# A change to a kernel

A Trainium2 kernel in raw Bass. Each change is traced through the code before it is run; then its result is given, and at the end why.

## The inputs

From the reference program:

~~~python
D_MODEL = 1024
BATCH = 1
SEQ = 1024
DEPTH = 2
DEC_BATCH = 8
DEC_SEQ = 1
PAST_LEN = 1024
PAGE_SIZE = 128
N_A_LAYERS = DEPTH // 2
N_B_LAYERS = DEPTH - N_A_LAYERS
A_HEAD = 64
A_HEADS = D_MODEL // A_HEAD
DECAY_LORA = 64
AAA_LORA = 64
GATE_LORA = 160
GN_EPS = 64e-5
B_HEAD = 64
B_HEADS = D_MODEL // (2 * B_HEAD)
ATTN_SCALE = B_HEAD ** -0.5
Q_BLOCK = 128
SUBLN_EPS = 1e-5
NEG = -1e30
D_FF = 4 * D_MODEL
LN_EPS = 1e-5
DN_ALPHA = (2 * DEPTH) ** 0.25
DN_BETA = (8 * DEPTH) ** -0.25
kernel_name = 'yoco_rwkv7_diffattn_decode_step'
~~~

## The kernel

This version passes the check below. Parts that the changes do not touch are left out, as marked.

~~~python
from contextlib import ExitStack
import math
from typing import NamedTuple
import concourse.bass as bass
from concourse import mybir
F32 = mybir.dt.float32
F32R = mybir.dt.float32r
I32 = mybir.dt.int32
ALU = mybir.AluOpType
ACT = mybir.ActivationFunctionType
AX = mybir.AxisListType
P = 128
D = 1024
KC = D // P
SEQ = 1024
NS = 8
T = SEQ + NS
NG = 3
G = T // NG
# ... lines 20 to 22 left out
GN_EPS = 64e-5
# ... lines 24 to 32 left out
V_W0, V_A0, V_KK, V_KA, V_RK, V_GNG, V_GNB = range(28, 35)
NM = 14
M_SHM, M_SCM, M_GTM, M_SHF, M_SCF, M_GTF = range(6)
M_KVSH, M_KVSC = 12, 13
S_R, S_K, S_V, S_LW, S_A, S_G, S_MIX = range(1, 8)
C_LEVEL = 0
C_UPPER = 7 * P
C_BLOCK = C_UPPER + 2 * P
# ... lines 41 to 44 left out
class Machine:
    def __init__(self, nc, io, ctx):
        self.nc, self.io = nc, io
        def sb(name, shape, dt=F32):
            return ctx.enter_context(nc.sbuf_tensor(name, shape, dt))
        self.ident = sb("ident", [P, P])
        self.mean = sb("mean_matrix", [P, P])
        self.eps = sb("eps", [P, 1])
        self.mods = sb("mods", [P, NM, KC, 1 + NS])
        self.cT = sb("c_cols", [P, KC, 1 + NS])
        self.vecs = sb("vecs", [P, NV * KC])
        self.acc6 = ctx.enter_context(nc.psum_tensor("acc", [P, 2, NG, 512], F32))
# ... lines 57 to 62 stand in the diff
        self.xt = nc.dram_tensor("scratch_x", (KC, P, T), F32, kind="Internal").ap()
        self.srows = nc.dram_tensor("scratch_sample_rows", (6, NS, D), F32, kind="Internal").ap()
        self.yrows = nc.dram_tensor("scratch_sample_y", (NS, D), F32, kind="Internal").ap()
        self.scr = nc.dram_tensor("scratch_mix", (8, KC, P, T), F32, kind="Internal").ap()
    def phase_sem(self, name):
        self.phase_sems.append(self.nc.alloc_semaphore(name=f"{name}_{self.phases}" if name in self.sem_names else name))
        self.sem_names.add(name)
        return self.phase_sems[-1]
    def end_phase(self):
        self.nc.clear_and_free_semaphores(self.phase_sems)
        self.nc.all_engine_barrier()
        self.phase_sems = []
        self.phases += 1
# ... lines 76 to 79 left out
def slab_of(w, mo, width=P):
    return w[:, mo * P:mo * P + width].rearrange("(k p) n -> p k n", p=P)
def setup_phase(m):
    nc, io = m.nc, m.io
    with ExitStack() as ctx:
        def sb(name, shape, dt=F32):
            return ctx.enter_context(nc.sbuf_tensor(name, shape, dt))
        def sem(name):
            return m.phase_sem(name)
        rows = sb("vec_rows", [P, 3, P])
# ... lines 90 to 93 left out
        NB = 4
# ... lines 95 to 101 left out
        block = ctx.enter_context(nc.Block())
# ... lines 103 to 132 left out
        def _(pool):
            nc.gpsimd.memset(m.mean[:], 1.0 / D)
            nc.gpsimd.memset(m.eps[:], LN_EPS)
            nc.gpsimd.memset(m.ident[:], 0.0).then_inc(ident0, 1)
            pool.wait_ge(ident0, 1)
            nc.gpsimd.affine_select(out=m.ident[:], in_=m.ident[:], compare_op=ALU.not_equal, fill=1.0, base=0,
                                    pattern=[[-1, P]], channel_multiplier=1).then_inc(ident1, 1)
        @block.scalar
        def _(act):
            act.wait_ge(c_in, 32)
            nc.scalar.activation(cexp[:], crow[:], ACT.Exp, scale=-1.0).then_inc(cexped, 1)
            for u in range(NU):
                act.wait_ge(ada_mm, u + 1)
                if u >= 2:
                    act.wait_ge(mod_t, u - 1)
                nc.scalar.activation(mrow[:, u % 2, :], m.acc[0][0:1 + NS, u % 3, :], ACT.Copy).then_inc(row_in, 1)
# ... lines 149 to 210 left out
    nc, io = m.nc, m.io
    with ExitStack() as ctx:
        def sb(name, shape, dt=F32):
            return ctx.enter_context(nc.sbuf_tensor(name, shape, dt))
# ... lines 215 to 220 left out
        stage = sb("x_cols", [P, 2, T])
        lastrows = sb("last_rows", [1 + NS, D])
        x_in = [sem(f"x_in{i}") for i in range(KC)]
        xs_in, turned, staged, h_done, xt_out = sem("xs_in"), sem("x_turned"), sem("x_staged"), sem("h_done"), [sem("xt_out0"), sem("xt_out1")]
        sh_t, sh_in, hs_done = sem("shift_turned"), sem("shift_in"), sem("h_sample_done")
        rows_t, rows_in, rows_out = sem("last_turned"), sem("last_in"), sem("last_out")
        block = ctx.enter_context(nc.Block())
# ... lines 228 to 264 left out
        def _(act):
            for c in range(KC):
                act.wait_ge(turned, c + 1)
                if c >= 2:
                    act.wait_ge(xt_out[c % 2], 16 * (c // 2))
                    act.wait_ge(h_done, c - 1)
                nc.scalar.activation(stage[:, c % 2, 0:SEQ].rearrange("p (a n) -> p a n", a=2), m.acc[c % 2][:, 0:2, :],
                                     ACT.Copy)
                nc.scalar.activation(stage[:, c % 2, SEQ:T], m.acc[c % 2][:, 2, 0:NS], ACT.Copy).then_inc(staged, 1)
            act.wait_ge(rows_t, 1)
            nc.scalar.activation(lastrows[:].rearrange("p (a n) -> p a n", a=2), m.acc[0][0:1 + NS, 0:2, :],
                                 ACT.Copy).then_inc(rows_in, 1)
# ... lines 277 to 299 left out
def project_phase(m, h1, shift):
    nc, io = m.nc, m.io
    with ExitStack() as ctx:
        def sb(name, shape, dt=F32):
            return ctx.enter_context(nc.sbuf_tensor(f"proj_{name}", shape, dt))
        sems = {}
        def S(name):
            if name not in sems:
                sems[name] = m.phase_sem(f"proj_{name}")
            return sems[name]
        def need(eng, name, n):
            if n > 0:
                eng.wait_ge(S(name), n)
        NRAW, NW, NB, NX, NOUT = 4, 3, 6, 3, 4
        GP = G - NS
        raw = sb("w_raw", [P, NRAW, KC, P])
        whi, wlo = sb("w_hi", [P, NW, KC, P], F32R), sb("w_lo", [P, NW, KC, P], F32R)
        xh, xl = sb("x_hi", [P, NX, KC, G], F32R), sb("x_lo", [P, NX, KC, G], F32R)
        xx, tmp = sb("xx", [P, KC, G]), sb("mix", [P, KC, G])
        w2wa, w2g, w2t = sb("w2_wa", [P, D]), sb("w2_g", [P, D]), sb("w2_g_tail", [32, D])
        lwa, lg, lt = sb("lora_wa", [P, G]), sb("lora_g", [P, G]), sb("lora_g_tail", [32, G])
        stage = sb("stage", [P, NOUT, 2, G])
        block = ctx.enter_context(nc.Block())
        MIX = {"r": 0, "k": 1, "v": 2, "w": 3, "a": 4, "g": 5, "t": 5}
        ORDER = "rwkagv"
        WIDTH = {"r": P, "k": P, "v": P, "w": 64, "a": P, "g": P, "t": 32}
        ROW = {"r": S_R, "k": S_K, "v": S_V, "wa": S_LW, "gg": S_G}
        jobs, state = [], {"slab": 0, "acc": 0, "unit": 0}
# ... lines 328 to 383 left out
        def _(sp):
            for s in range(NS_):
                need(sp, "lo", s - NRAW + 1)
                for cols, src in weights(slabs[s]):
                    nc.sync.dma_start(raw[:, s % NRAW, :, cols], src).then_inc(S(f"w_in{s % NRAW}"), 16)
# ... lines 389 to 465 left out
                            V.tensor_copy(xh[:, x, k, :], tmp[:, k, :]).then_inc(S("x_hi"), 1)
# ... lines 467 to 474 left out
                        V.tensor_copy(xh[:, x], tmp[:]).then_inc(S("x_hi"), 1)
                        need(dve, "x_hi", KC + use)
                        V.tensor_tensor(xl[:, x], tmp[:], xh[:, x].bitcast(F32), ALU.subtract).then_inc(S("x_mix"), 1)
# ... lines 478 to 525 left out
def scan_phase(m):
    nc, io = m.nc, m.io
    with ExitStack() as ctx:
        def sb(name, shape, dt=F32):
            return ctx.enter_context(nc.sbuf_tensor(name, shape, dt))
        sems = {}
        def S(name):
            if name not in sems:
                sems[name] = m.phase_sem(name)
            return sems[name]
        def need(eng, name, n):
            if n > 0:
                eng.wait_ge(S(name), n)
        L, NQ, HQ = 64, 16, 8
# ... lines 540 to 543 left out
        ones64 = sb("head_ones", [P, P])
# ... lines 545 to 550 left out
        t1, nrm, k2, cum = sb("t1", [P, SEQ]), sb("nrm", [P, SEQ]), sb("k2", [P, SEQ]), sb("cum", [P, SEQ])
# ... lines 552 to 559 left out
        st, stf = sb("st", [P, 2, HQ, L]), sb("st_final", [P, L])
        fac = sb("fac", [P, 2, NQ])
        y, tail = sb("y", [P, 2, NQ, L]), sb("tail", [P, SEQ])
        bonus = sb("bonus", [P, 3, SEQ])
        stat, stat2 = sb("stat", [P, NQ]), sb("stat2", [P, NQ])
        wkv, epst = sb("wkv_out", [L, P]), sb("eps_gn", [P, 1])
# ... lines 566 to 572 left out
        block = ctx.enter_context(nc.Block())
# ... lines 574 to 603 left out
            def load(name, c):
                tile, j = tiles[name]
                nc.sync.dma_start(tile[:], m.scr[j, c, :, 0:SEQ]).then_inc(S("in_" + name), 16)
# ... lines 607 to 646 left out
        def _(pool):
            pool.wait_ge(S("masks_in"), 80)
            need(pool, "consts", 9)
            for u in range(NJ):
                need(pool, "prn", u + 1)
                need(pool, "seed_mm", u)
                nc.gpsimd.tensor_tensor(x0T[:], nT[:, u % 2], over_q(levs[:, 0]), ALU.mult).then_inc(S("xt0"), 1)
                need(pool, "xt0", u + 1)
                nc.gpsimd.tensor_tensor(x0T[:], x0T[:], over_q(eye[:]), ALU.add).then_inc(S("xt1"), 1)
# ... lines 656 to 954 left out
        def _(dve):
# ... lines 956 to 980 left out
                V.tensor_tensor(k2[:], k2[:], k[:], ALU.mult).then_inc(S("k2"), 1)
# ... lines 982 to 995 left out
                V.scalar_tensor_tensor(t1[:], r[:], col(V_RK, c), k2[:], ALU.mult, ALU.mult).then_inc(S("rk"), 1)
# ... lines 997 to 1057 left out
            for n in SLOTS:
# ... lines 1059 to 1066 left out
                for s in range(11):
# ... lines 1068 to 1151 left out
                    if s == 9:
# ... lines 1153 to 1158 left out
                        if inv:
                            need(dve, "mod_t", n + 1)
                            for i in range(3):
                                mod, qt = 2 + (3 * n + i) // 4, (3 * n + i) % 4
                                bias = m.vecs[:, mod * KC + 2 * qt:mod * KC + 2 * qt + 2]
# ... lines 1164 to 1169 left out
                            guard(cp)
# ... lines 1171 to 1249 stand in the diff
            V.reciprocal(t1[:], t1[:]).then_inc(S("guard"), 1)
            dve.wait_ge(S("guard"), 2)
# ... lines 1252 to 1279 stand in the diff
            dve.wait_ge(S("gn"), 2)
            V.tensor_scalar(y[:], y[:], s1[:, 0:1], None, ALU.add).then_inc(S("gn"), 1)
            dve.wait_ge(S("gn"), 3)
# ... lines 1283 to 1325 stand in the diff
    mo: int
    part: int
    use: int
# ... lines 1329 to 1341 stand in the diff
        def need(eng, name, n):
            if n > 0:
                eng.wait_ge(S(name), n)
# ... lines 1345 to 1361 stand in the diff
        row = {"k": S_K, "v": S_V, "q": S_R}
        sc_f, sh_f, gt_f = (6 * layer + i for i in (M_SCF, M_SHF, M_GTF))
        block = ctx.enter_context(nc.Block())
        jobs = []
        def add(kind, g, mo, part, use, first=True, last=True, back=0):
# ... lines 1367 to 1420 left out
        def norms(slot, step, i=0):
# ... lines 1422 to 1429 left out
        def zg(g):
            return z[:, :, g * G:(g + 1) * G]
# ... lines 1432 to 1443 left out
        @block.sync
        def _(sp):
# ... lines 1446 to 1463 stand in the diff
                need(sp, "y_mid", 1)
                nc.sync.dma_start(io["y_prompt"][0, at:at + n, :], mid_rows[0:n]).then_inc(S("mid_out"), 16)
                need(sp, "mid_out", 16)
        @block.gpsimd
        def _(pool):
            for i in range(NJ):
                need(pool, "hi", i + 1)
                need(pool, "mm", i - NW + 1)
                nc.gpsimd.tensor_tensor(wlo[:, i % NW], raw[:, i % NRAW], whi[:, i % NW].bitcast(F32), ALU.subtract).then_inc(S("lo"), 1)
        @block.tensor
        def _(pe):
            T_ = nc.tensor
            def y_rows(g, i):
# ... lines 1477 to 1480 left out
                for k in range(KC):
# ... lines 1482 to 1487 stand in the diff
                        need(pe, "y_rows", 3 * (L - NG))
                    T_.matmul(m.aux[0][:, 0:G], m.mean[:], sums[:], start=True, stop=True).then_inc(S("mean"), 1)
# ... lines 1490 to 1503 left out
                if j.first and j.acc >= NB:
                    need(pe, *freed[j.acc - NB])
                if j.use >= 3 and use_start[j.use] == s:
# ... lines 1507 to 1512 stand in the diff
                        need(pe, "x_mix", k + 1)
                    if j.kind == "down":
                        c = (j.part % 2) * KC + k
# ... lines 1516 to 1543 left out
        def _(act):
            A = nc.scalar.activation
            def high(i):
                act.wait_ge(S(f"w_in{i % NRAW}"), 16 * (i // NRAW + 1))
                need(act, "mm", i - NW + 1)
                A(whi[:, i % NW], raw[:, i % NRAW], ACT.Copy).then_inc(S("hi"), 1)
            high(0)
            for g in range(NG):
                nc.scalar.dma_start(zg(g), m.xt[:, :, g * G:(g + 1) * G].rearrange("c p t -> p c t")).then_inc(S(f"z_in{g}"), 16)
            high(1)
# ... lines 1554 to 1559 stand in the diff
                if s < NJ and jobs[s].kind == "up":
# ... lines 1561 to 1563 left out
                    A(t[:, n % 2, :], bank(jobs[s].acc), ACT.Relu).then_inc(S("taken"), 1)
# ... lines 1565 to 1573 left out
                for L in norms(s, "square"):
                    need(act, "centred", L + 1)
# ... lines 1576 to 1582 stand in the diff
                    A(rstd[:], m.aux[1][:, 0:G], ACT.Sqrt, bias=m.eps[:, 0:1]).then_inc(S("std"), 1)
                for L, half in [(L, 0) for L in norms(s, "affine")] + [(L, 1) for L in norms(s, "affine", 1)]:
# ... lines 1585 to 1640 left out
        def _(dve):
            V = nc.vector
            def split(src, u, n):
                V.tensor_copy(xh[:, u % 2], src).then_inc(S("x_hi"), 1)
                need(dve, "x_hi", n)
                return V.tensor_tensor(xl[:, u % 2], src, xh[:, u % 2].bitcast(F32), ALU.subtract)
            for k in range(KC):
                dve.wait_ge(S(f"mix_in{k}"), 16)
                V.tensor_copy(xh[:, 0, k, :], xm[:, k, :]).then_inc(S("x_hi"), 1)
# ... lines 1650 to 1663 stand in the diff
                        n = sum(1 for i in jobs[0:s] if i.kind == "up")
# ... lines 1665 to 1699 left out
                for L in norms(s, "sum"):
# ... lines 1701 to 1704 left out
                    V.tensor_reduce(sums[:], zg(L % NG).rearrange("p k t -> p t k"), AX.X, ALU.add).then_inc(S("sum"), 1)
                for L in norms(s, "centre"):
                    need(dve, "mean", L + 1)
                    V.tensor_tensor(zg(L % NG), zg(L % NG), m.aux[0][:, 0:G].unsqueeze(1).to_broadcast([P, KC, G]),
# ... lines 1709 to 1715 stand in the diff
                    need(dve, "rstd", L + 1)
                    V.tensor_tensor(zg(L % NG), zg(L % NG), rstd[:].unsqueeze(1).to_broadcast([P, KC, G]), ALU.mult).then_inc(S("scaled"), 1)
# ... lines 1718 to 1733 left out
                for u in mod_uses(s, 1):
                    n = nth_mod(u)
# ... lines 1736 to 1742 stand in the diff
                    need(dve, "squared", TAIL + k + 1)
                    if k == 0:
                        V.tensor_copy(sums[:], sq[:, k, :]).then_inc(S("running"), 1)
# ... lines 1746 to 1750 left out
                    V.tensor_tensor(zt[:, k, :], zt[:, k, :], m.aux[0][:, 0:G], ALU.subtract).then_inc(S("centred"), 1)
# ... lines 1752 to 1760 left out
                    V.tensor_tensor(zt[:, k, :], zt[:, k, :], rstd[:], ALU.mult).then_inc(S("scaled"), 1)
# ... lines 1762 to 1768 stand in the diff
            return ctx.enter_context(nc.sbuf_tensor(f"att_{name}", shape, dt))
        sems = {}
        def S(name):
            if name not in sems:
                sems[name] = m.phase_sem(f"att_{name}")
            return sems[name]
        def need(eng, name, n):
            if n > 0:
                eng.wait_ge(S(name), n)
        NH, NP, NPAGE = KC, 8, 8 * NS
        ORDER = (7, 0, 6, 1, 5, 2, 4, 3)
# ... lines 1780 to 1787 left out
# ... lines 1788 to 1796 stand in the diff
        kp, prod = sb("k_page", [P, NK, D]), sb("k_prod", [P, NR, D])
        qb, vp = sb("q_row_all", [P, 2, D]), sb("v_page", [P, NV, D])
        rows = vp[0:NS, 0:3, :]
# ... lines 1800 to 1804 left out
        half, sign, cm = sb("halves", [P, 2]), sb("sign", [P, 1]), sb("cm", [P, 2])
# ... lines 1806 to 1809 left out
        block = ctx.enter_context(nc.Block())
# ... lines 1811 to 1871 left out
        def _(sp):
# ... lines 1873 to 1907 left out
            for u in range(NU):
# ... lines 1909 to 1926 left out
                if b is not None:
# ... lines 1928 to 1933 stand in the diff
        @block.gpsimd
        def _(pool):
            for u in range(END):
                for j in pages_of(u):
                    b = j // NP
                    pool.wait_ge(S(f"k_in{j % NK}"), 16 * (j // NK + 1))
                    if j % NP == 0:
                        pool.wait_ge(S(f"qb{b % 2}"), 16 * (b // 2 + 1))
                    need(pool, "red", j - NR + 1)
# ... lines 1943 to 1954 stand in the diff
# ... lines 1955 to 2081 left out
        def _(dve):
# ... lines 2083 to 2137 left out
            for u in range(END):
# ... lines 2139 to 2144 left out
                if 1 <= u <= NU:
# ... lines 2146 to 2155 stand in the diff
                    V.reciprocal(rs[:], ss[:]).then_inc(S("rrms"), 1)
                    need(dve, "rrms", h)
# ... lines 2158 to 2198 left out
        def _(act):
# ... lines 2200 to 2232 left out
            def turned(name):
                w, part = name[1], name[2]
# ... lines 2235 to 2238 left out
            def take(w):
                h, i = w // KC, blocks(w) - 1
                need(act, "o_mm", w + 1)
# ... lines 2242 to 2247 stand in the diff
                    head_rows(b, i)
# ... lines 2249 to 2281 left out
            for u in range(END):
# ... lines 2283 to 2290 left out
                if 0 <= w < NU:
# ... lines 2292 to 2299 stand in the diff
                    A(pr[0:GR, :], pr[0:GR, :], ACT.Exp, bias=pmx[0:GR, 0:1], scale=ATTN_SCALE, accum_out=pl[0:GR, 0:1]).then_inc(S("page_exp"), 1)
            for name in ("k_out", "v_out", "mix_out"):
                act.wait_ge(S(name), 16 * NH)
def program(nc, io):
    with ExitStack() as ctx:
# ... lines 2305 to 2307 left out
        with ExitStack() as mix:
# ... lines 2309 to 2311 left out
            m.end_phase()
            project_phase(m, h, shift)
# ... lines 2314 to 2329 stand in the diff
              "k_sample", "v_sample", "wkv_sample", "shift_sample"]
def masks():
# ... lines 2332 to 2350 left out
    arrays, io = {}, {}
# ... lines 2352 to 2355 left out
        io[name] = nc.dram_tensor(f"in_{name}", a.shape, mybir.dt.from_np(a.dtype), kind="ExternalInput").ap()
    for name, shape in zip(_OUT_NAMES, _OUTS):
        io[name] = nc.dram_tensor(f"out_{name}", shape, F32, kind="ExternalOutput").ap()
# ... lines 2359 to 2361 left out
~~~

## The check

Each version is built for the chip and then run in the instruction-level simulator with its race detector on. The run must end, and the outputs must be finite and agree with the reference within bounds. A version can fail by a data race, a semaphore race, a deadlock, NaN or inf, wrong values, a read of memory that it has not written, or a refusal by the build. The simulator fills memory that was never written with NaN and refuses most reads of bytes that still belong to an earlier tile.

## Change 1, to the kernel above

~~~diff
--- before.py
+++ after.py
@@ -57,6 +57,7 @@
         self.acc = [self.acc6[:, i] for i in range(2)]
         self.aux2 = ctx.enter_context(nc.psum_tensor("aux", [P, 2, 512], F32))
         self.aux = [self.aux2[:, i, :] for i in range(2)]
+        self.ahead = {f"w_in{i}": ctx.enter_context(nc.semaphore(f"ahead_w_in{i}")) for i in range(4)}
         self.phase_sems = []
         self.sem_names = set()
         self.phases = 0
@@ -1171,79 +1172,77 @@
             dve.wait_ge(S("mods"), NJ)
             for mod in (2, 4, 5, 7, 8, 10, 11, 13):
                 V.tensor_scalar_add(m.mods[:, mod, :, :], m.mods[:, mod, :, :], 1.0)
-def sample_scan_phase(m):
-    nc, io = m.nc, m.io
-    with ExitStack() as ctx:
-        def sb(name, shape, dt=F32):
-            return ctx.enter_context(nc.sbuf_tensor(name, shape, dt))
-        sems = {}
-        def S(name):
-            if name not in sems:
-                sems[name] = m.phase_sem(name)
-            return sems[name]
-        ones64 = sb("sample_ones", [P, P])
-        cols = sb("sample_in", [P, 6, KC, NS])
-        kf, t1, t2, k2, bs = (sb(f"sample_{x}", [P, KC, NS]) for x in ("kf", "t1", "t2", "k2", "bonus"))
-        smp = sb("sample_pack", [P, KC, 6, NS])
-        smprow = sb("sample_packed_rows", [6 * NS, D])
-        vec = sb("sample_vecs", [P, 6, 64])
-        st = sb("sample_state", [P, 64, 64])
-        tmp = sb("sample_tmp", [P, 64, 64])
-        sa, y, y2 = sb("sample_sa", [P, 64]), sb("sample_y", [P, 64]), sb("sample_y2", [P, 64])
-        s1, s2, eps = sb("sum1", [P, 1]), sb("sum2", [P, 1]), sb("eps_gn_sample", [P, 1])
-        yr = sb("sample_rows", [NS, D])
-        yT = sb("sample_cols", [P, KC, NS])
+class SampleScan:
+    def __init__(self, m, sb, S, pair, stage, relu):
+        self.m, self.nc, self.io, self.S = m, m.nc, m.io, S
+        self.ones64 = sb("ones64", [P, P])
+        self.cols = relu[:].rearrange("p i n -> p (i n)")[:, 0:6 * KC * NS].rearrange("p (i k n) -> p i k n", i=6, k=KC)
+        self.c_k, self.c_a, self.c_lw, self.c_r, self.c_v, self.c_g = (self.cols[:, i] for i in range(6))
+        self.kf, self.t1, self.t2, self.k2, self.bs = (sb(f"sample_{x}", [P, KC, NS]) for x in ("kf", "t1", "t2", "k2", "bonus"))
+        self.yT = sb("sample_cols", [P, KC, NS])
+        flat_pair = pair[:].rearrange("p a k n -> p (a k n)")
+        self.st = flat_pair[:, 0:64 * 64].rearrange("p (i j) -> p i j", i=64)
+        self.vec = flat_pair[:, 64 * 64:64 * 64 + 6 * 64].rearrange("p (i j) -> p i j", i=6)
+        self.smp = flat_pair[:, 64 * 64 + 6 * 64:64 * 64 + 12 * 64].rearrange("p (k i n) -> p k i n", k=KC, i=6)
+        self.tmp = sb("sample_tmp", [P, 32, 64])
+        flat_stage = stage[:].rearrange("p i n -> p (i n)")
+        self.smprow, self.yr = flat_stage[0:6 * NS, 0:D], flat_stage[0:NS, 0:D]
+        self.sa, self.y, self.y2 = sb("sample_sa", [P, 64]), sb("sample_y", [P, 64]), sb("sample_y2", [P, 64])
+        self.s1, self.s2, self.eps = sb("sum1", [P, 1]), sb("sum2", [P, 1]), sb("eps_gn", [P, 1])
+    def over_i(self, n):
+        return self.vec[:, n, :].unsqueeze(1).to_broadcast([P, 32, 64])
+    def over_j(self, t):
+        return t.unsqueeze(2).to_broadcast([P, 32, 64])
+    def per_channel(self, vi):
+        return self.m.vecs[:, vi * KC:(vi + 1) * KC].unsqueeze(2).to_broadcast([P, KC, NS])
+    def load_columns(self, sp):
+        m, nc, S = self.m, self.nc, self.S
+        for i, j in enumerate((S_K, S_A, S_LW, S_R, S_V, S_G)):
+            nc.sync.dma_start(self.cols[:, i], m.scr[j, :, :, SEQ:T].rearrange("c p n -> p c n")).then_inc(S("cols"), 16)
+        nc.sync.dma_start(self.ones64[:], self.io["masks"][:, C_BLOCK:C_BLOCK + P]).then_inc(S("cols"), 16)
+    def load_state(self, sp):
+        sp.wait_ge(self.S("x_mix"), KC + 1)
+        self.nc.sync.dma_start(self.st, self.io["state_wkv"][0].rearrange("b h i j -> (b h) i j")).then_inc(self.S("state_in"), 16)
+    def turn_vectors(self, sp):
+        m, nc, S = self.m, self.nc, self.S
+        sp.wait_ge(S("smprow"), 1)
+        nc.sync.dma_start(m.srows.rearrange("v b n -> (v b) n"), self.smprow).then_inc(S("rows_out"), 16)
+        sp.wait_ge(S("rows_out"), 16)
+        nc.sync.dma_start(self.vec, m.srows.rearrange("v b (h n) -> (b h) v n", n=64)).then_inc(S("vec_in"), 16)
+    def store_state(self, sp):
+        sp.wait_ge(self.S("wkv"), 16)
+        self.nc.sync.dma_start(self.io["wkv_sample"][0].rearrange("b h i j -> (b h) i j"), self.st).then_inc(self.S("state_out"), 16)
+    def turn_rows(self, sp):
+        m, nc, S = self.m, self.nc, self.S
+        sp.wait_ge(S("yn"), 1)
+        nc.sync.dma_start(m.yrows.rearrange("b (h n) -> (b h) n", n=64), self.y2[:]).then_inc(S("y_out"), 16)
+        sp.wait_ge(S("y_out"), 16)
+        nc.sync.dma_start(self.yr, m.yrows).then_inc(S("y_back"), 16)
+    def vector(self, dve, s):
+        V, S, m = self.nc.vector, self.S, self.m
+        kf, t1, t2, k2, bs, smp, vec = self.kf, self.t1, self.t2, self.k2, self.bs, self.smp, self.vec
+        st, tmp, sa, y, y2, s1, s2 = self.st, self.tmp, self.sa, self.y, self.y2, self.s1, self.s2
         r, w, k, v, a, b = range(6)
-        block = ctx.enter_context(nc.Block())
-        c_k, c_a, c_lw, c_r, c_v, c_g = (cols[:, i] for i in range(6))
-        def over_i(n):
-            return vec[:, n, :].unsqueeze(1).to_broadcast([P, 64, 64])
-        def over_j(t):
-            return t.unsqueeze(2).to_broadcast([P, 64, 64])
-        def per_channel(vi):
-            return m.vecs[:, vi * KC:(vi + 1) * KC].unsqueeze(2).to_broadcast([P, KC, NS])
-        def flat(t):
-            return t.rearrange("p c n -> p (c n)")
-        @block.sync
-        def _(sp):
-            for i, j in enumerate((S_K, S_A, S_LW, S_R, S_V, S_G)):
-                nc.sync.dma_start(cols[:, i], m.scr[j, :, :, SEQ:T].rearrange("c p n -> p c n")).then_inc(S("cols"), 16)
-            nc.sync.dma_start(ones64[:], io["masks"][:, C_BLOCK:C_BLOCK + P]).then_inc(S("cols"), 16)
-            nc.sync.dma_start(st[:], io["state_wkv"][0].rearrange("b h i j -> (b h) i j")).then_inc(S("in"), 16)
-            sp.wait_ge(S("smprow"), 1)
-            nc.sync.dma_start(m.srows.rearrange("v b n -> (v b) n"), smprow[:]).then_inc(S("rows_out"), 16)
-            sp.wait_ge(S("rows_out"), 16)
-            nc.sync.dma_start(vec[:], m.srows.rearrange("v b (h n) -> (b h) v n", n=64)).then_inc(S("in"), 16)
-            sp.wait_ge(S("state"), 3)
-            nc.sync.dma_start(io["wkv_sample"][0].rearrange("b h i j -> (b h) i j"), st[:]).then_inc(S("state_out"), 16)
-            sp.wait_ge(S("yn"), 1)
-            nc.sync.dma_start(m.yrows.rearrange("b (h n) -> (b h) n", n=64), y2[:]).then_inc(S("y_out"), 16)
-            sp.wait_ge(S("y_out"), 16)
-            nc.sync.dma_start(yr[:], m.yrows).then_inc(S("y_back"), 16)
-            sp.wait_ge(S("out"), 4)
-            nc.sync.dma_start(m.scr[S_MIX, :, :, SEQ:T].rearrange("c p n -> p c n"), yT[:]).then_inc(S("mixed"), 16)
-            sp.wait_ge(S("mixed"), 16)
-            sp.wait_ge(S("state_out"), 16)
-        @block.vector
-        def _(dve):
-            V = nc.vector
-            V.memset(eps[:], GN_EPS).then_inc(S("eps"), 1)
+        per_channel, over_i, over_j = self.per_channel, self.over_i, self.over_j
+        if s == 1:
+            V.memset(self.eps[:], GN_EPS).then_inc(S("eps"), 1)
             dve.wait_ge(S("cols"), 112)
-            V.tensor_tensor(kf[:], c_k, per_channel(V_KK), ALU.mult).then_inc(S("kf"), 1)
-            V.tensor_tensor(k2[:], c_a, per_channel(V_KA), ALU.mult).then_inc(S("k2"), 1)
+            V.tensor_tensor(kf[:], self.c_k, per_channel(V_KK), ALU.mult).then_inc(S("kf"), 1)
+            V.tensor_tensor(k2[:], self.c_a, per_channel(V_KA), ALU.mult).then_inc(S("k2"), 1)
             dve.wait_ge(S("kf"), 1)
             V.tensor_tensor(t1[:], kf[:], kf[:], ALU.mult).then_inc(S("sq"), 1)
             dve.wait_ge(S("k2"), 1)
             V.tensor_tensor(k2[:], k2[:], per_channel(V_KA), ALU.subtract).then_inc(S("k2"), 1)
             dve.wait_ge(S("k2"), 2)
-            V.scalar_tensor_tensor(k2[:], k2[:], 1.0, c_k, ALU.add, ALU.mult).then_inc(S("k2"), 1)
-            V.tensor_tensor(t2[:], c_r, per_channel(V_RK), ALU.mult).then_inc(S("rk"), 1)
+            V.scalar_tensor_tensor(k2[:], k2[:], 1.0, self.c_k, ALU.add, ALU.mult).then_inc(S("k2"), 1)
+            V.tensor_tensor(t2[:], self.c_r, per_channel(V_RK), ALU.mult).then_inc(S("rk"), 1)
             dve.wait_ge(S("k2"), 3)
             dve.wait_ge(S("rk"), 1)
             V.tensor_tensor(t2[:], t2[:], k2[:], ALU.mult).then_inc(S("rk"), 1)
-            V.tensor_copy(smp[:, :, r, :], c_r)
+            V.tensor_copy(smp[:, :, r, :], self.c_r)
             V.tensor_copy(smp[:, :, k, :], k2[:])
-            V.tensor_copy(smp[:, :, v, :], c_v)
+            V.tensor_copy(smp[:, :, v, :], self.c_v)
+        if s == 3:
             dve.wait_ge(S("nrm"), 1)
             V.tensor_scalar_max(t1[:], t1[:], 1e-12).then_inc(S("guard"), 1)
             dve.wait_ge(S("guard"), 1)
@@ -1252,28 +1251,35 @@
             V.tensor_tensor(kf[:], kf[:], t1[:], ALU.mult).then_inc(S("kf"), 1)
             dve.wait_ge(S("kf"), 2)
             V.tensor_scalar(smp[:, :, a, :], kf[:], -1.0, None, ALU.mult)
-            V.tensor_tensor(smp[:, :, b, :], kf[:], c_a, ALU.mult).then_inc(S("pack"), 1)
+            V.tensor_tensor(smp[:, :, b, :], kf[:], self.c_a, ALU.mult).then_inc(S("pack"), 1)
             dve.wait_ge(S("bn_mm"), 1)
-            V.tensor_tensor(bs[:], m.aux[1][:, 0:KC * NS].rearrange("p (c n) -> p c n", c=KC), c_v, ALU.mult).then_inc(S("bs"), 1)
-            dve.wait_ge(S("in"), 32)
-            V.tensor_tensor(tmp[:], st[:], over_i(a), ALU.mult).then_inc(S("sa"), 1)
-            dve.wait_ge(S("sa"), 1)
-            V.tensor_reduce(sa[:], tmp[:], AX.X, ALU.add).then_inc(S("sa"), 1)
-            V.tensor_tensor(st[:], st[:], over_i(w), ALU.mult).then_inc(S("state"), 1)
-            dve.wait_ge(S("sa"), 2)
-            V.tensor_tensor(tmp[:], over_j(sa[:]), over_i(b), ALU.mult).then_inc(S("ab"), 1)
-            dve.wait_ge(S("ab"), 1)
-            dve.wait_ge(S("state"), 1)
-            V.tensor_tensor(st[:], st[:], tmp[:], ALU.add).then_inc(S("state"), 1)
-            dve.wait_ge(S("state"), 2)
-            V.tensor_tensor(tmp[:], over_j(vec[:, v, :]), over_i(k), ALU.mult).then_inc(S("vk"), 1)
-            dve.wait_ge(S("vk"), 1)
-            V.tensor_tensor(st[:], st[:], tmp[:], ALU.add).then_inc(S("state"), 1)
-            dve.wait_ge(S("state"), 3)
-            V.tensor_tensor(tmp[:], st[:], over_i(r), ALU.mult).then_inc(S("sr"), 1)
-            dve.wait_ge(S("sr"), 1)
-            V.tensor_reduce(y[:], tmp[:], AX.X, ALU.add).then_inc(S("y"), 1)
-            dve.wait_ge(S("y"), 1)
+            V.tensor_tensor(bs[:], m.aux[1][:, 0:KC * NS].rearrange("p (c n) -> p c n", c=KC), self.c_v, ALU.mult).then_inc(S("bs"), 1)
+        if s == 5:
+            dve.wait_ge(S("vec_in"), 16)
+            dve.wait_ge(S("state_in"), 16)
+        for step in {5: range(0, 4), 6: range(4, 9), 7: range(9, 11), 8: range(11, 15), 9: range(15, 18)}.get(s, ()):
+            half, op = step // 9, step % 9
+            part, rows = st[:, 32 * half:32 * half + 32], slice(32 * half, 32 * half + 32)
+            if step:
+                dve.wait_ge(S("wkv"), step)
+            if op == 0:
+                V.tensor_tensor(tmp[:], part, over_i(a), ALU.mult).then_inc(S("wkv"), 1)
+            if op == 1:
+                V.tensor_reduce(sa[:, rows], tmp[:], AX.X, ALU.add).then_inc(S("wkv"), 1)
+            if op == 2:
+                V.tensor_tensor(part, part, over_i(w), ALU.mult).then_inc(S("wkv"), 1)
+            if op == 3:
+                V.tensor_tensor(tmp[:], over_j(sa[:, rows]), over_i(b), ALU.mult).then_inc(S("wkv"), 1)
+            if op == 5:
+                V.tensor_tensor(tmp[:], over_j(vec[:, v, rows]), over_i(k), ALU.mult).then_inc(S("wkv"), 1)
+            if op in (4, 6):
+                V.tensor_tensor(part, part, tmp[:], ALU.add).then_inc(S("wkv"), 1)
+            if op == 7:
+                V.tensor_tensor(tmp[:], part, over_i(r), ALU.mult).then_inc(S("wkv"), 1)
+            if op == 8:
+                V.tensor_reduce(y[:, rows], tmp[:], AX.X, ALU.add).then_inc(S("wkv"), 1)
+        if s == 10:
+            dve.wait_ge(S("wkv"), 18)
             V.tensor_reduce(s1[:], y[:], AX.X, ALU.add).then_inc(S("gn"), 1)
             dve.wait_ge(S("gn"), 1)
             V.tensor_scalar(s1[:], s1[:], -1.0 / 64, None, ALU.mult).then_inc(S("gn"), 1)
@@ -1283,43 +1289,66 @@
             V.tensor_tensor(y2[:], y[:], y[:], ALU.mult).then_inc(S("gn"), 1)
             dve.wait_ge(S("gn"), 4)
             V.tensor_reduce(s2[:], y2[:], AX.X, ALU.add).then_inc(S("gn"), 1)
-            dve.wait_ge(S("std"), 1)
+        if s == 12:
+            dve.wait_ge(S("std_gn"), 1)
             V.reciprocal(s1[:], s2[:]).then_inc(S("gn"), 1)
             dve.wait_ge(S("gn"), 6)
             V.tensor_scalar(y2[:], y[:], s1[:, 0:1], None, ALU.mult).then_inc(S("yn"), 1)
-            dve.wait_ge(S("turned"), 1)
-            V.tensor_tensor(yT[:], m.aux[0][:, 0:KC * NS].rearrange("p (c n) -> p c n", c=KC), per_channel(V_GNG),
-                            ALU.mult).then_inc(S("out"), 1)
-            for n, other, op in ((1, per_channel(V_GNB), ALU.add), (2, bs[:], ALU.add), (3, c_g, ALU.mult)):
-                dve.wait_ge(S("out"), n)
-                V.tensor_tensor(yT[:], yT[:], other, op).then_inc(S("out"), 1)
-        @block.scalar
-        def _(act):
+    def columns(self, dve, out):
+        V, S, m, yT = self.nc.vector, self.S, self.m, self.yT
+        dve.wait_ge(S("turned"), 1)
+        V.tensor_tensor(yT[:], m.aux[0][:, 0:KC * NS].rearrange("p (c n) -> p c n", c=KC), self.per_channel(V_GNG),
+                        ALU.mult).then_inc(S("sample_out"), 1)
+        dve.wait_ge(S("sample_out"), 1)
+        V.tensor_tensor(yT[:], yT[:], self.per_channel(V_GNB), ALU.add).then_inc(S("sample_out"), 1)
+        dve.wait_ge(S("sample_out"), 2)
+        V.tensor_tensor(yT[:], yT[:], self.bs[:], ALU.add).then_inc(S("sample_out"), 1)
+        dve.wait_ge(S("sample_out"), 3)
+        V.tensor_tensor(out, yT[:], self.c_g, ALU.mult).then_inc(S("sample_out"), 1)
+        dve.wait_ge(S("sample_out"), 4)
+    def scalar(self, act, s):
+        nc, S, m, t1, s2 = self.nc, self.S, self.m, self.t1, self.s2
+        if s == 1:
             act.wait_ge(S("cols"), 112)
-            nc.scalar.activation(smp[:, :, w, :], c_lw, ACT.Exp).then_inc(S("pack"), 1)
+            act.wait_ge(S("x_mix"), KC + 1)
+            nc.scalar.activation(self.smp[:, :, 1, :], self.c_lw, ACT.Exp).then_inc(S("pack"), 1)
+        if s == 2:
             act.wait_ge(S("ss_mm"), 1)
-            nc.scalar.activation(flat(t1[:]), m.aux[0][:, 0:KC * NS], ACT.Sqrt).then_inc(S("nrm"), 1)
+            nc.scalar.activation(t1[:].rearrange("p c n -> p (c n)"), m.aux[0][:, 0:KC * NS], ACT.Sqrt).then_inc(S("nrm"), 1)
+        if s == 4:
             act.wait_ge(S("packed"), 1)
-            nc.scalar.activation(smprow[:].rearrange("p (a n) -> p a n", a=2), m.acc[0][0:6 * NS, 0:2, :], ACT.Copy).then_inc(S("smprow"), 1)
+            nc.scalar.activation(self.smprow.rearrange("p (a n) -> p a n", a=2), m.aux2[0:6 * NS, 0:2, :], ACT.Copy).then_inc(S("smprow"), 1)
+        if s == 11:
             act.wait_ge(S("eps"), 1)
             act.wait_ge(S("gn"), 5)
-            nc.scalar.activation(s2[:], s2[:], ACT.Sqrt, bias=eps[:, 0:1], scale=1.0 / 64).then_inc(S("std"), 1)
-        @block.tensor
-        def _(pe):
+            nc.scalar.activation(s2[:], s2[:], ACT.Sqrt, bias=self.eps[:, 0:1], scale=1.0 / 64).then_inc(S("std_gn"), 1)
+    def tensor(self, pe, s):
+        nc, S, m = self.nc, self.S, self.m
+        if s == 2:
             pe.wait_ge(S("cols"), 112)
             pe.wait_ge(S("sq"), 1)
-            nc.tensor.matmul(m.aux[0][:, 0:KC * NS], ones64[:], flat(t1[:]), start=True, stop=True).then_inc(S("ss_mm"), 1)
+            nc.tensor.matmul(m.aux[0][:, 0:KC * NS], self.ones64[:], self.t1[:].rearrange("p c n -> p (c n)"), start=True, stop=True).then_inc(S("ss_mm"), 1)
             pe.wait_ge(S("rk"), 2)
-            nc.tensor.matmul(m.aux[1][:, 0:KC * NS], ones64[:], flat(t2[:]), start=True, stop=True).then_inc(S("bn_mm"), 1)
+            nc.tensor.matmul(m.aux[1][:, 0:KC * NS], self.ones64[:], self.t2[:].rearrange("p c n -> p (c n)"), start=True, stop=True).then_inc(S("bn_mm"), 1)
+        if s == 4:
             pe.wait_ge(S("pack"), 2)
+            pe.wait_ge(S("nrm"), 1)
+            pe.wait_ge(S("bs"), 1)
             for c in range(KC):
-                last = nc.tensor.transpose(m.acc[0][0:6 * NS, c // 4, (c % 4) * P:(c % 4 + 1) * P],
-                                           smp[:, c].rearrange("p v n -> p (v n)"), m.ident[:])
+                last = nc.tensor.transpose(m.aux2[0:6 * NS, c // 4, (c % 4) * P:(c % 4 + 1) * P],
+                                           self.smp[:, c].rearrange("p v n -> p (v n)"), m.ident[:])
             last.then_inc(S("packed"), 1)
+        if s == 11:
+            pe.wait_ge(S("smprow"), 1)
+        if s == 13:
             pe.wait_ge(S("y_back"), 16)
+            pe.wait_ge(S("centred"), 1)
             for c in range(KC):
-                last = nc.tensor.transpose(m.aux[0][:, c * NS:(c + 1) * NS], yr[:, c * P:(c + 1) * P], m.ident[0:NS, 0:NS])
+                last = nc.tensor.transpose(m.aux[0][:, c * NS:(c + 1) * NS], self.yr[:, c * P:(c + 1) * P], m.ident[0:NS, 0:NS])
             last.then_inc(S("turned"), 1)
+def first_weights(m, raw):
+    for i in range(4):
+        m.nc.sync.dma_start(raw[:, i], slab_of(m.io["b_w_o"][0], i)).then_inc(m.ahead[f"w_in{i}"], 16)
 class Job(NamedTuple):
     kind: str
     g: int
@@ -1329,13 +1358,15 @@
     first: bool
     last: bool
     acc: int
-def dense_phase(m, z, layer, gate):
+def dense_phase(m, z, layer, gate, raw=None):
     nc, io = m.nc, m.io
     with ExitStack() as ctx:
         def sb(name, shape, dt=F32):
             return ctx.enter_context(nc.sbuf_tensor(f"dense{layer}_{name}", shape, dt))
         sems = {}
         def S(name):
+            if layer == 1 and name in m.ahead:
+                return m.ahead[name]
             if name not in sems:
                 sems[name] = m.phase_sem(f"dense{layer}_{name}")
             return sems[name]
@@ -1345,17 +1376,20 @@
         NRAW, NW, NB, NOUT = 4, 3, 6, 3
         GP = G - NS
         HALF = 2 * KC
-        raw = sb("w_raw", [P, NRAW, KC, P])
+        if raw is None:
+            raw = sb("w_raw", [P, NRAW, KC, P])
         whi, wlo = sb("w_hi", [P, NW, KC, P], F32R), sb("w_lo", [P, NW, KC, P], F32R)
         xh, xl = sb("x_hi", [P, 2, KC, G], F32R), sb("x_lo", [P, 2, KC, G], F32R)
         hh, hl = sb("hid_hi", [P, HALF, G], F32R), sb("hid_lo", [P, HALF, G], F32R)
-        xm, sq = sb("x_mod", [P, KC, G]), sb("squares", [P, KC, G])
+        pair = sb("x_mod_and_squares", [P, 2, KC, G])
+        xm, sq = pair[:, 0], pair[:, 1]
         t = sb("relu", [P, 2, G])
         sums, rstd, tmp8 = sb("sums", [P, G]), sb("rstd", [P, G]), sb("tmp8", [P, NS])
         mids = sb("mid_rows", [P, D]) if layer == 1 else None
         stage = sb("stage", [P, NOUT, G]) if layer == 0 else None
         rows = sb("rows", [P, 2, D]) if layer == 1 else None
-        last_rows, mid_rows = (xm[:].rearrange("p k n -> p (k n)")[:, 0:2 * D].rearrange("p (i n) -> p i n", i=2), mids) if layer == 1 else (None, None)
+        last_rows, mid_rows = (xm.rearrange("p k n -> p (k n)")[:, 0:2 * D].rearrange("p (i n) -> p i n", i=2), mids) if layer == 1 else (None, None)
+        sample = SampleScan(m, sb, S, pair, stage, t) if layer == 0 else None
         w_out = io["a_w_o" if layer == 0 else "b_w_o"][0]
         w_up, w_down = io["ffn_w1"][layer], io["ffn_w2"][layer]
         w_proj = {"k": io["kv_w_k"], "v": io["kv_w_v"], "q": io["b_w_q"][0]}
@@ -1446,18 +1480,37 @@
             def load(i):
                 need(sp, "lo", i - NRAW + 1)
                 nc.sync.dma_start(raw[:, i % NRAW], weights(jobs[i])).then_inc(S(f"w_in{i % NRAW}"), 16)
-            load(0)
+            if layer == 0:
+                load(0)
             for k in range(KC):
                 nc.sync.dma_start(xm[:, k, :], m.scr[S_MIX, k, :, 0:G]).then_inc(S(f"mix_in{k}"), 16)
-                if k == 1:
+                if layer == 0 and k == 1:
                     load(1)
-            load(2)
-            nc.sync.dma_start(sq[:], m.scr[S_MIX, :, :, G:2 * G].rearrange("c p t -> p c t")).then_inc(S("mix_in_b"), 16)
-            load(3)
-            sp.wait_ge(S("x_mix"), KC)
-            nc.sync.dma_start(xm[:], m.scr[S_MIX, :, :, 2 * G:T].rearrange("c p t -> p c t")).then_inc(S("mix_in_c"), 16)
+            if layer == 0:
+                load(2)
+            nc.sync.dma_start(sq, m.scr[S_MIX, :, :, G:2 * G].rearrange("c p t -> p c t")).then_inc(S("mix_in_b"), 16)
+            if layer == 0:
+                load(3)
+                sample.load_columns(sp)
+            else:
+                sp.wait_ge(S("x_mix"), KC)
+                nc.sync.dma_start(xm, m.scr[S_MIX, :, :, 2 * G:T].rearrange("c p t -> p c t")).then_inc(S("mix_in_c"), 16)
             for i in range(4, NJ):
                 load(i)
+                if layer == 0 and i == 4:
+                    sample.load_state(sp)
+                if layer == 0 and i == 7:
+                    sample.turn_vectors(sp)
+                if layer == 0 and i == 14:
+                    sample.store_state(sp)
+                if layer == 0 and i == 15:
+                    sp.wait_ge(S("state_out"), 16)
+                    sp.wait_ge(S("wkv"), 18)
+                    nc.sync.dma_start(xm[:, :, 0:GP], m.scr[S_MIX, :, :, 2 * G:SEQ].rearrange("c p t -> p c t")).then_inc(S("mix_in_c"), 16)
+                if layer == 0 and i == 16:
+                    sample.turn_rows(sp)
+            if layer == 0:
+                sp.wait_ge(S("state_out"), 16)
             if TAIL:
                 n0, n = y_tiles(NG - 1)[1]
                 at = (NG - 1) * G + n0
@@ -1482,6 +1535,8 @@
                     last = T_.transpose(m.aux2[0:n, k // 4, (k % 4) * P:(k % 4 + 1) * P], z[:, k, g * G + n0:g * G + n0 + n], m.ident[:])
                 last.then_inc(S("y_turned"), 1)
             for s in SLOTS:
+                if layer == 0:
+                    sample.tensor(pe, s)
                 for L in norms(s, "mean"):
                     need(pe, "sum", L + 1)
                     if layer == 1 and L > NG:
@@ -1507,6 +1562,8 @@
                     need(pe, "x_mod", nth_mod(j.use))
                 if use_start[j.use] == s and j.use in (1, 2):
                     need(pe, "x_mix", KC + j.use)
+                    if layer == 0 and j.use == 2:
+                        need(pe, "x_prompt", 1)
                 need(pe, "hi", s + 1)
                 for k in range(KC):
                     if s == 0:
@@ -1554,6 +1611,8 @@
             for s in SLOTS:
                 if s + 2 < NJ:
                     high(s + 2)
+                if layer == 0:
+                    sample.scalar(act, s)
                 if s in (0, 4, 8):
                     act.wait_ge(S(f"z_in{s // 4}"), 16)
                     A(zg(s // 4), zg(s // 4), ACT.Copy, scale=ALPHA).then_inc(S("alpha"), 1)
@@ -1576,7 +1635,10 @@
                     need(act, "sumsq", L)
                     if L == 0:
                         need(act, "x_mix", KC + 1)
-                    A(sq[:], zg(L % NG), ACT.Square).then_inc(S("squared"), 1)
+                        if layer == 0:
+                            need(act, "wkv", 18)
+                            need(act, "state_out", 16)
+                    A(sq, zg(L % NG), ACT.Square).then_inc(S("squared"), 1)
                 for L in norms(s, "std"):
                     need(act, "var", L + 1)
                     need(act, "scaled", L)
@@ -1650,14 +1712,29 @@
                 need(dve, "x_hi", k + 1)
                 V.tensor_tensor(xl[:, 0, k, :], xm[:, k, :], xh[:, 0, k, :].bitcast(F32), ALU.subtract).then_inc(S("x_mix"), 1)
             dve.wait_ge(S("mix_in_b"), 16)
-            split(sq[:], 1, KC + 1).then_inc(S("x_mix"), 1)
+            split(sq, 1, KC + 1).then_inc(S("x_mix"), 1)
             his = KC + 1
             for s in SLOTS:
-                if s == KC:
+                if layer == 0:
+                    sample.vector(dve, s)
+                if layer == 0 and s == 13:
                     dve.wait_ge(S("mix_in_c"), 16)
                     need(dve, "mm", KC)
                     his += 1
-                    split(xm[:], 2, his).then_inc(S("x_mix"), 1)
+                    V.tensor_copy(xh[:, 0, :, 0:GP], xm[:, :, 0:GP]).then_inc(S("x_hi"), 1)
+                    need(dve, "x_hi", his)
+                    V.tensor_tensor(xl[:, 0, :, 0:GP], xm[:, :, 0:GP], xh[:, 0, :, 0:GP].bitcast(F32), ALU.subtract).then_inc(S("x_prompt"), 1)
+                if layer == 0 and s == 14:
+                    sample.columns(dve, xm[:, :, GP:G])
+                    his += 1
+                    V.tensor_copy(xh[:, 0, :, GP:G], xm[:, :, GP:G]).then_inc(S("x_hi"), 1)
+                    need(dve, "x_hi", his)
+                    V.tensor_tensor(xl[:, 0, :, GP:G], xm[:, :, GP:G], xh[:, 0, :, GP:G].bitcast(F32), ALU.subtract).then_inc(S("x_mix"), 1)
+                if layer == 1 and s == KC:
+                    dve.wait_ge(S("mix_in_c"), 16)
+                    need(dve, "mm", KC)
+                    his += 1
+                    split(xm, 2, his).then_inc(S("x_mix"), 1)
                 if s < NJ and jobs[s].last:
                     j = jobs[s]
                     if j.kind == "up":
@@ -1709,7 +1786,7 @@
                                     ALU.subtract).then_inc(S("centred"), 1)
                 for L in norms(s, "sumsq"):
                     need(dve, "squared", L + 1)
-                    V.tensor_reduce(sums[:], sq[:].rearrange("p k t -> p t k"), AX.X, ALU.add).then_inc(S("sumsq"), 1)
+                    V.tensor_reduce(sums[:], sq.rearrange("p k t -> p t k"), AX.X, ALU.add).then_inc(S("sumsq"), 1)
                 for L in norms(s, "rstd"):
                     need(dve, "std", L + 1)
                     V.reciprocal(rstd[:], rstd[:]).then_inc(S("rstd"), 1)
@@ -1736,7 +1813,7 @@
                     need(dve, "x_h", n)
                     need(dve, "mm", use_end[u - 2] + 1)
                     his += 1
-                    split(xm[:], u, his).then_inc(S("x_mod"), 1)
+                    split(xm, u, his).then_inc(S("x_mod"), 1)
             if TAIL:
                 zt = zg(NG - 1)
                 def gather(k):
@@ -1762,7 +1839,7 @@
                 n0, n = y_tiles(NG - 1)[1]
                 need(dve, "y_turned", 3 * (NG - 1) + 1)
                 V.tensor_copy(mid_rows[0:n].rearrange("p (a n) -> p a n", a=2), m.acc[0][0:n, 0:2, :]).then_inc(S("y_mid"), 1)
-def attention_phase(m):
+def attention_phase(m, raw):
     nc, io = m.nc, m.io
     with ExitStack() as ctx:
         def sb(name, shape, dt=F32):
@@ -1788,9 +1865,9 @@
         pm = (sb("probs_long", [P, 2, SEQ]), sb("probs_short", [P, 2, SEQ // 2]))
         at = (sb("attn_long", [P, 2, SEQ]), sb("attn_short", [P, 2, SEQ // 2]))
         aT = (sb("attn_cols_long", [P, SEQ]), sb("attn_cols_short", [P, SEQ // 2]))
-        o, osq, outT = sb("o", [P, 2, KC, P]), sb("o_sq", [P, KC, P]), sb("out_cols", [P, SEQ])
+        o, osq, outT = sb("o", [P, 2, KC, P]), sb("o_sq", [P, P]), sb("out_cols", [P, SEQ])
         mx, nb, l, rl, w1 = (sb(x, [P, 4, 2]) for x in ("max", "neg_max", "sums", "weights", "ratio"))
-        ss, rs = sb("ss", [P, KC]), sb("rms", [P, KC])
+        ss, rs, sums2 = sb("ss", [P, KC]), sb("rms", [P, KC]), sb("square_sums", [P, 2, KC])
         lq, eps, gcol = sb("lam_rows", [P, 2, P]), sb("eps", [P, 2]), sb("subln_g", [P, 2])
         ls, lam = sb("lam_sums", [P, 2]), sb("neg_lambda", [P, 1])
         qs, ks, vs = (sb(f"sample_{x}", [P, NH, NS]) for x in "qkv")
@@ -1928,6 +2005,7 @@
                     while vj < NPAGE and (vj - NV) // NP <= b:
                         v_page(vj)
                         vj += 1
+            first_weights(m, raw)
             sp.wait_ge(S("out"), 1)
             nc.sync.dma_start(m.scr[S_MIX, :, :, SEQ:T].rearrange("h p n -> p h n"), outc[:]).then_inc(S("sample_out"), 16)
             sp.wait_ge(S("sample_out"), 16)
@@ -1943,12 +2021,6 @@
                     if j == pages_of(u)[0]:
                         need(pool, "attn", u - 1)
                     nc.gpsimd.tensor_tensor(prod[:, j % NR, :], kp[:, j % NK, :], qb[:, b % 2, :], ALU.mult).then_inc(S("prod"), 1)
-                if u % KC == 3 and u > 3:
-                    h = u // KC - 1
-                    if h < NH:
-                        need(pool, "take", KC * h + KC)
-                        need(pool, "ss", h)
-                        nc.gpsimd.tensor_tensor(osq[:], o[:, h % 2], o[:, h % 2], ALU.mult).then_inc(S("osq"), 1)
         @block.tensor
         def _(pe):
             T_ = nc.tensor
@@ -2146,10 +2218,6 @@
                     combine(u - 1)
                 for j in todo:
                     page_sums(j)
-                if r == 4 and 1 <= h <= NH:
-                    need(dve, "osq", h)
-                    need(dve, "rrms", h - 1)
-                    V.tensor_reduce(ss[:], osq[:], AX.X, ALU.add).then_inc(S("ss"), 1)
                 if r == 5 and 1 <= h <= NH:
                     need(dve, "rms", h)
                     need(dve, "on", h - 1)
@@ -2242,6 +2310,9 @@
                 if h >= 2:
                     need(act, "t_mm", nth["fin", h - 2, 1] + 1)
                 A(o[:, h % 2, i, :], ob[:, 0:P], ACT.Copy, scale=rl[:, w % 4, 0:1]).then_inc(S("take"), 1)
+                need(act, "take", w + 1)
+                need(act, "rms", h - 1)
+                A(osq[:], o[:, h % 2, i, :], ACT.Square, accum_out=sums2[:, h % 2, i:i + 1]).then_inc(S("squared"), 1)
             def extra(name):
                 what, b, i = name
                 if what == "rows":
@@ -2292,8 +2363,9 @@
                     take(w)
                 h, r = divmod(u, KC)
                 if r == 4 and 1 <= h <= NH:
-                    need(act, "ss", h)
-                    A(ss[:], ss[:], ACT.Sqrt, bias=eps[:, 0:1], scale=1.0 / P).then_inc(S("rms"), 1)
+                    need(act, "squared", KC * h)
+                    need(act, "rrms", h - 1)
+                    A(ss[:], sums2[:, (h - 1) % 2, :], ACT.Sqrt, bias=eps[:, 0:1], scale=1.0 / P).then_inc(S("rms"), 1)
                 g = group(u, 1)
                 if g is not None:
                     need(act, "page_nb", 2 * g + 2)
@@ -2314,16 +2386,15 @@
             m.end_phase()
         scan_phase(m)
         m.end_phase()
-        sample_scan_phase(m)
-        m.end_phase()
         with nc.sbuf_tensor("z", [P, KC, T], F32) as z:
             dense_phase(m, z, 0, M_GTM)
             m.end_phase()
-        attention_phase(m)
-        m.end_phase()
-        with nc.sbuf_tensor("z1", [P, KC, T], F32) as z:
-            dense_phase(m, z, 1, 6 + M_GTM)
+        with nc.sbuf_tensor("w_raw1", [P, 4, KC, P], F32) as raw:
+            attention_phase(m, raw)
             m.end_phase()
+            with nc.sbuf_tensor("z1", [P, KC, T], F32) as z:
+                dense_phase(m, z, 1, 6 + M_GTM, raw)
+                m.end_phase()
 _OUTS = [(1, SEQ, D), (NS, 1, D), (1, SEQ, 8, 2, 64), (1, SEQ, 8, P), (1, 1, 16, 64, 64), (1, 1, D),
          (NS, 1, 8, 2, 64), (NS, 1, 8, P), (1, NS, 16, 64, 64), (1, NS, D)]
 _OUT_NAMES = ["y_prompt", "y_sample", "k_prompt", "v_prompt", "wkv_prompt", "shift_prompt",
~~~

### Trace

1. Hunks in order.
 - `m.ahead`: four long-lived semaphores.
 - `SampleScan` replaces the separate sample phase. Its tiles alias `pair` (`xm`, `sq`), `stage` and `t`; its PSUM is `aux2`.
 - `first_weights` loads four slabs into `raw` during attention.
 - `dense_phase`: `raw` argument, `S` redirected in layer 1, `pair`, sync order, PE, ACT and DVE hooks, and the third mix block split into prompt and sample columns.
 - Attention: squares move from Pool to ACT with `accum_out`; `osq` shrinks; `sums2` is new.
 - `program`: sample phase dropped; `w_raw1` spans attention and dense 1.

2. Aliases in `pair`. G = 344, so `xm` is floats 0..2751 and `sq` 2752..5503 per partition. `st` is 0..4095, `vec` 4096..4479, `smp` 4480..4863. Does the state load hit unread mix data? `load_state` has `sp.wait_ge(self.S("x_mix"), KC + 1)`: eight chunk splits plus the `sq` split, so both halves have been read. ACT waits for the same 9 before writing `smp`; DVE writes `smp` after its own split, with waits on its later computes (`kf` 1, `k2` 3, `rk` 1) in between. `vec` is loaded later on the sync queue, past that wait. Closed.

3. Aliases in `t` and `stage`. `cols` needs 6*8*8 = 384 of 688 floats. Its last reader is `columns` at s = 14 (`self.c_g`). The first Relu into `t` follows an up job's matmuls; the use-2 matmuls wait for x_mix 10, which is raised after `columns`. If uses run in numeric order on PE (the job list is left out), Relu is later. `stage` is 1032 floats; `smprow` and `yr` take 1024. `yr` lands after `rows_out` has been waited for on sync, and PE waits for `y_back`.

4. Semaphore totals. `cols`: six loads plus `ones64`, 7*16 = 112, as waited. `gn`: 1 to 5 at s = 10, 6 at s = 12. `pack`: ACT 1 plus DVE 1, waited as 2. `kf` reaches 2. `x_hi`: 9 before the slots, 10 at s = 13, 11 at s = 14, and `his` steps with it. `x_mix` reaches 10 at s = 14. PE at use 2 waits for x_mix 10 and `x_prompt` 1, so both column ranges of `xh[:, 0]` and `xl[:, 0]` are covered. The overwrite of `xh[:, 0]` waits `mm` KC, the end of use 0.

5. State update by hand. Steps 0..8 are half 0 and 9..17 half 1; each waits for `wkv` = step. Step 0 writes `tmp`, 1 reduces to `sa[:, 0:32]`, 2 decays, 3 forms sa*b, 4 adds, 5 forms v*k, 6 adds, 7 and 8 give `y`. The last write of `st` is step 15, which raises `wkv` to 16; `store_state` waits for 16. Steps 16 and 17 only read `st`. Shapes are [P, 32, 64] throughout. The arithmetic equals the removed code's.

6. Reuse after the update. Sync at i = 15 waits state_out 16 and wkv 18, then loads `xm[:, :, 0:GP]`: columns 688..1023, 336 wide. DVE waits `mix_in_c` at s = 13 before writing `xm[:, :, GP:G]` at s = 14, so the store is also past. ACT's first Square into `sq` needs wkv 18 and state_out 16, so `vec` and `st` are finished with. `smp` was read by PE before `packed`, which `smprow` and `vec_in` follow.

7. PSUM. At s = 2, aux[0] holds ss and aux[1] the bonus. PE at s = 4 waits `nrm` and `bs` before transposing into both banks. The first norm mean in aux[0] needs `sum` 1. DVE passes s = 5 only after `vec_in`, hence after ACT's read; PE also waits `smprow` at 11. At s = 13 PE waits `centred` 1, which ends the DVE read of aux[0], then writes the turned rows. The next mean needs `sum` 2, on DVE in a later slot than `columns`, if the second group's norm follows its jobs 8..15. No bank is shared unordered.

8. Does anything wait in a circle? `turn_vectors` after load(7) needs `smprow` at slot 4; ACT there needs slab 6, already loaded. `store_state` after load(14): load(14) needs lo 11, hence hi 11, from ACT's slot 8, before any first-group Square; wkv 16 comes at DVE slot 9. load(15) needs lo 12, ACT slot 9. load(16) needs lo 13: hi 13 from ACT slot 10 and mm 10. `turn_rows` then needs `yn`, DVE slot 12, which needs `std_gn`, ACT slot 11: slab 13 and mm 11, both available. PE slot 13 needs `y_back`, so jobs up to 12 suffice.

9. One dependence stays: PE slot 13 needs `centred` 1. If the first mean or centre sat at slot 13 or later on PE, this would be a cycle. The slot table in `norms` is left out. Group 0 ends at job 7, and the PE wait on `smprow` at 11 just ahead of `norms(s, "mean")` fits a mean around there. Nothing printed shows a cycle.

10. Early weights. Jobs 0..3 of layer 1 must be `b_w_o` slabs 0..3; `w_out` is `io["b_w_o"][0]` there. Each `ahead` semaphore gets 16 in attention, then 16 per load from i = 4, matching `16 * (i // NRAW + 1)`. `end_phase` clears only `phase_sems`, so a count in flight survives. `w_raw1` stays allocated over both phases, and its previous users lie before a barrier.

11. Attention squares. ACT waits `take` w+1 before Square reads `o`. `need(act, "rms", h - 1)` frees `sums2[:, h % 2]` from head h-2. At r = 4, `squared` KC*h covers all eight columns; the old path waited there for `ss`, hence for the same takes, so ACT had already issued them. `ss` is guarded by `rrms` h-1. ACT supports an accumulator output summing along the free dim (the Trainium skill's activation-table page). Removed increments `osq` and `ss` lose their printed waits too.

12. Space in dense 0, bytes per partition: z 33024, raw 16384, whi+wlo 24576, xh+xl 44032, hh+hl 44032, pair 22016, t 2752, sums+rstd 2752, tmp8 32, stage 4128: 193728. Sample tiles: 512 + 1280 + 256 + 8192 + 768 + 12 = 11020. Persistent: 512 + 512 + 4 + 4032 + 288 plus `vecs`, at most 1536 as `vec_rows` holds 384 rows: 6884. Sum 211632 against about 212,800 (the about 208 KiB of the Trainium skill's SBUF page), leaving about 1,200. It fits, also with small rounding. Attention gains 16384 less 3584 plus 64; its total cannot be formed.

13. Weighing. The riskiest access is the reuse of `pair` for state and mix columns, closed by `sp.wait_ge(S("state_out"), 16)` and `wkv` 18. Residual risks are the unseen norm slots (a deadlock) and attention space. No printed line produces a fault, so the forecast is a pass.

Verdict before the run: it passes the check (chance of passing: 78 in 100).

### Result

The version passed the check.

## Why change 1 passed

A near version was refused by the build:

~~~text
AssertionError: ran out of SBUF while allocating tensor dense0_sample_state (dt.float32[128, 64, 64]); need 16384B, have 7488B (base=221856, top=229344)
  line 2386, in program: dense_phase(m, z, 0, M_GTM)
  line 1389, in dense_phase: sample = SampleScan(m, sb, S, pair, stage, t) if layer == 0 else None
  line 1187, in __init__: self.st = sb("sample_state", [P, 64, 64])
  line 1362, in sb: return ctx.enter_context(nc.sbuf_tensor(f"dense{layer}_{name}", shape, dt))
~~~

From that version to this one (the hunks that bear on the fault; 5 others are left out):

~~~diff
--- before.py
+++ after.py
@@ -1181,16 +1181,17 @@
         self.kf, self.t1, self.t2, self.k2, self.bs = (sb(f"sample_{x}", [P, KC, NS]) for x in ("kf", "t1", "t2", "k2", "bonus"))
         self.yT = sb("sample_cols", [P, KC, NS])
-        self.smp = sb("sample_pack", [P, KC, 6, NS])
+        flat_pair = pair[:].rearrange("p a k n -> p (a k n)")
+        self.st = flat_pair[:, 0:64 * 64].rearrange("p (i j) -> p i j", i=64)
+        self.vec = flat_pair[:, 64 * 64:64 * 64 + 6 * 64].rearrange("p (i j) -> p i j", i=6)
+        self.smp = flat_pair[:, 64 * 64 + 6 * 64:64 * 64 + 12 * 64].rearrange("p (k i n) -> p k i n", k=KC, i=6)
+        self.tmp = sb("sample_tmp", [P, 32, 64])
         flat_stage = stage[:].rearrange("p i n -> p (i n)")
         self.smprow, self.yr = flat_stage[0:6 * NS, 0:D], flat_stage[0:NS, 0:D]
-        self.vec = sb("sample_vecs", [P, 6, 64])
-        self.st = sb("sample_state", [P, 64, 64])
-        self.tmp = pair[:].rearrange("p a k n -> p (a k n)")[:, 0:64 * 64].rearrange("p (i j) -> p i j", i=64)
         self.sa, self.y, self.y2 = sb("sample_sa", [P, 64]), sb("sample_y", [P, 64]), sb("sample_y2", [P, 64])
         self.s1, self.s2, self.eps = sb("sum1", [P, 1]), sb("sum2", [P, 1]), sb("eps_gn", [P, 1])
     def over_i(self, n):
-        return self.vec[:, n, :].unsqueeze(1).to_broadcast([P, 64, 64])
+        return self.vec[:, n, :].unsqueeze(1).to_broadcast([P, 32, 64])
     def over_j(self, t):
-        return t.unsqueeze(2).to_broadcast([P, 64, 64])
+        return t.unsqueeze(2).to_broadcast([P, 32, 64])
     def per_channel(self, vi):
         return self.m.vecs[:, vi * KC:(vi + 1) * KC].unsqueeze(2).to_broadcast([P, KC, NS])
@@ -1256,27 +1258,27 @@
             dve.wait_ge(S("vec_in"), 16)
             dve.wait_ge(S("state_in"), 16)
-            V.tensor_tensor(tmp, st[:], over_i(a), ALU.mult).then_inc(S("sa"), 1)
-            dve.wait_ge(S("sa"), 1)
-            V.tensor_reduce(sa[:], tmp, AX.X, ALU.add).then_inc(S("sa"), 1)
-        if s == 6:
-            V.tensor_tensor(st[:], st[:], over_i(w), ALU.mult).then_inc(S("state"), 1)
-            dve.wait_ge(S("sa"), 2)
-            V.tensor_tensor(tmp, over_j(sa[:]), over_i(b), ALU.mult).then_inc(S("ab"), 1)
-        if s == 7:
-            dve.wait_ge(S("ab"), 1)
-            dve.wait_ge(S("state"), 1)
-            V.tensor_tensor(st[:], st[:], tmp, ALU.add).then_inc(S("state"), 1)
-        if s == 8:
-            dve.wait_ge(S("state"), 2)
-            V.tensor_tensor(tmp, over_j(vec[:, v, :]), over_i(k), ALU.mult).then_inc(S("vk"), 1)
-            dve.wait_ge(S("vk"), 1)
-            V.tensor_tensor(st[:], st[:], tmp, ALU.add).then_inc(S("state"), 1)
-        if s == 9:
-            dve.wait_ge(S("state"), 3)
-            V.tensor_tensor(tmp, st[:], over_i(r), ALU.mult).then_inc(S("sr"), 1)
-            dve.wait_ge(S("sr"), 1)
-            V.tensor_reduce(y[:], tmp, AX.X, ALU.add).then_inc(S("y"), 1)
+        for step in {5: range(0, 4), 6: range(4, 9), 7: range(9, 11), 8: range(11, 15), 9: range(15, 18)}.get(s, ()):
+            half, op = step // 9, step % 9
+            part, rows = st[:, 32 * half:32 * half + 32], slice(32 * half, 32 * half + 32)
+            if step:
+                dve.wait_ge(S("wkv"), step)
+            if op == 0:
+                V.tensor_tensor(tmp[:], part, over_i(a), ALU.mult).then_inc(S("wkv"), 1)
+            if op == 1:
+                V.tensor_reduce(sa[:, rows], tmp[:], AX.X, ALU.add).then_inc(S("wkv"), 1)
+            if op == 2:
+                V.tensor_tensor(part, part, over_i(w), ALU.mult).then_inc(S("wkv"), 1)
+            if op == 3:
+                V.tensor_tensor(tmp[:], over_j(sa[:, rows]), over_i(b), ALU.mult).then_inc(S("wkv"), 1)
+            if op == 5:
+                V.tensor_tensor(tmp[:], over_j(vec[:, v, rows]), over_i(k), ALU.mult).then_inc(S("wkv"), 1)
+            if op in (4, 6):
+                V.tensor_tensor(part, part, tmp[:], ALU.add).then_inc(S("wkv"), 1)
+            if op == 7:
+                V.tensor_tensor(tmp[:], part, over_i(r), ALU.mult).then_inc(S("wkv"), 1)
+            if op == 8:
+                V.tensor_reduce(y[:, rows], tmp[:], AX.X, ALU.add).then_inc(S("wkv"), 1)
         if s == 10:
-            dve.wait_ge(S("y"), 1)
+            dve.wait_ge(S("wkv"), 18)
             V.tensor_reduce(s1[:], y[:], AX.X, ALU.add).then_inc(S("gn"), 1)
             dve.wait_ge(S("gn"), 1)
~~~

The place that the message names is SBUF in `dense_phase(m, z, 0, M_GTM)`, where the sample tiles join the dense tiles. What keeps it right is `self.st = flat_pair[:, 0:64 * 64]...`, with `vec` and `smp` beside it: 4096 + 384 + 384 = 4864 of the 5504 floats of `pair`.

The near version gave those three their own bytes and put `tmp` in `pair`. Its message shows the limit: base 221856, top 229344, 7488 B left, while `sample_state` needs 64 * 64 * 4 = 16384 B, so it was 8896 B short.

Moving `tmp` out at full size would also cost 16384 B. It therefore became `sb("sample_tmp", [P, 32, 64])`, 8192 B, and the update runs in two halves, `half, op = step // 9, step % 9`.

From the message's base, dropping `smp` and `vec` (1536 B each) gives 218784. Adding 8192 for `tmp` and 768 for `sa`, `y` and `y2` gives 227744. The three one-column tiles add 12 B unpadded, so about 1588 B stay free.

The deciding rule is the allocator's limit, from the message.

The trace in hindsight. The forecast was right. No step that the verdict rests on is false; step 5 is loose where it says that steps 16 and 17 read `st`, since step 17 reduces `tmp` and does not touch `st`. Step 12 decided the space question. Its spare of about 1,200 B used an upper bound for `vecs`; the message's base gives about 1588 B, so both fit. Steps 2, 5 and 6 closed the aliasing of `pair`. Steps 3 and 7 leaned in part on job order and norm slots, and step 9 wholly on the left-out slot table of `norms`. Step 12 could not form the attention total. The pass settles these doubts for the build and simulator: no cycle, no reported race, and enough space in attention. No run on a chip is shown.

To carry over. When a phase is folded into another whose tiles stay live, add up SBUF in bytes at the last allocation. For each tile then laid over another, find the wait that ends the old reads and the one that guards the reuse.
